# A change to a kernel

A Trainium2 kernel in raw Bass. Each change is traced through the code before it is run; then its result is given, and at the end why.

## The inputs

From the reference program:

~~~python
D_MODEL = 1024
BATCH = 1
SEQ = 1024
DEPTH = 1
HEAD_DIM = 64
HEADS_PER_GROUP = 4
DILATION_GROUPS = ((128, 1), (512, 4), (2048, 16))
N_GROUPS = len(DILATION_GROUPS)
ATTN_WIDTH = N_GROUPS * HEADS_PER_GROUP * HEAD_DIM
ATTN_OUT = HEADS_PER_GROUP * HEAD_DIM
ROPE_THETA = 500000.0
ROPE_DIM = HEAD_DIM // 4
NEG_BIG = -1e30
HYENA_WIDTH = D_MODEL // 2
HYENA_ORDER = 2
HYENA_EMB = 33
HYENA_BANDS = (HYENA_EMB - 1) // 2
HYENA_FILTER_HIDDEN = 64
HYENA_SHORT = 3
HYENA_DECAY_SHORT_PCT = 0.3
HYENA_DECAY_LONG_PCT = 1.5
HYENA_DECAY_TARGET = 1e-2
HYENA_FILTER_INIT = 0.05
PEER_HEADS = 8
PEER_NKEYS = 128
PEER_EXPERTS = PEER_NKEYS * PEER_NKEYS
PEER_KEY_DIM = 128
PEER_TOPK = 16
PEER_CHUNK = 128
N_BRANCH = 2
IN_WIDTH = (HYENA_ORDER + 1) * HYENA_WIDTH + 3 * ATTN_WIDTH + N_BRANCH * D_MODEL
DN_ALPHA = (2.0 * DEPTH) ** 0.25
DN_BETA = (8.0 * DEPTH) ** -0.25
ADA_INIT = 0.2
LN_EPS = 1e-5
kernel_name = 'hybrid_hyena_dilated_attn_peer_encoder'
def setup_inputs(seed: int = 0) -> dict:
    key = jax.random.key(seed)
    ks = jax.random.split(key, 32)
    f32 = jnp.float32
    def nrm(k, shape, scale):
        return jax.random.normal(k, shape, f32) * scale
    L, D, HW, HFH = DEPTH, D_MODEL, HYENA_WIDTH, HYENA_FILTER_HIDDEN
    return {
        'x': nrm(ks[0], (BATCH, SEQ, D), 1.0),
        'c': nrm(ks[1], (BATCH, D), 1.0),
        'positions': jnp.broadcast_to(jnp.arange(SEQ, dtype=jnp.int32)[None, :], (BATCH, SEQ)),
        'w_ada': nrm(ks[2], (L, D, 6 * D), ADA_INIT * D ** -0.5),
        'b_ada': nrm(ks[3], (L, 6 * D), 0.02),
        'w_in': nrm(ks[4], (L, D, IN_WIDTH), D ** -0.5),
        'hy_conv_w': nrm(ks[5], (L, HYENA_SHORT, 3 * HW), HYENA_SHORT ** -0.5),
        'hy_conv_b': nrm(ks[6], (L, 3 * HW), 0.02),
        'hy_f1_w': nrm(ks[7], (L, HYENA_EMB, HFH), HYENA_EMB ** -0.5),
        'hy_f1_b': nrm(ks[8], (L, HFH), 0.1),
        'hy_f1_freq': 1.0 + nrm(ks[9], (L, HFH), 0.01),
        'hy_f2_w': nrm(ks[10], (L, HFH, HFH), HFH ** -0.5),
        'hy_f2_b': nrm(ks[11], (L, HFH), 0.1),
        'hy_f2_freq': 1.0 + nrm(ks[12], (L, HFH), 0.01),
        'hy_f3_w': nrm(ks[13], (L, HFH, 2 * HYENA_ORDER * HW), HYENA_FILTER_INIT * HFH ** -0.5),
        'hy_bias': nrm(ks[14], (L, HYENA_ORDER, HW), 1.0),
        'w_branch_hyena': nrm(ks[15], (L, HW, D), HW ** -0.5),
        'w_branch_attn': nrm(ks[16], (L, ATTN_OUT, D), ATTN_OUT ** -0.5),
        'w_out': nrm(ks[17], (L, D, D), DN_BETA * D ** -0.5),
        'ln1_g': 1.0 + nrm(ks[18], (L, D), 0.01),
        'ln1_b': nrm(ks[19], (L, D), 0.01),
        'peer_wq': nrm(ks[20], (L, D, PEER_HEADS * 2 * PEER_KEY_DIM), D ** -0.5),
        'peer_keys': nrm(ks[21], (L, PEER_HEADS, 2, PEER_NKEYS, PEER_KEY_DIM), PEER_KEY_DIM ** -0.5),
        'peer_u': nrm(ks[22], (L, PEER_EXPERTS, D), D ** -0.5),
        'peer_v': nrm(ks[23], (L, PEER_EXPERTS, D), DN_BETA),
        'ln2_g': 1.0 + nrm(ks[24], (L, D), 0.01),
        'ln2_b': nrm(ks[25], (L, D), 0.01),
    }
def setup_inputs(seed=0):
    import zlib
    import numpy as np
    out = dict(_drawn_inputs(seed))
    spreads = {}
    factors = {'hy_f1_freq': 7.466, 'hy_f2_freq': 7.204, 'ln2_g': 5.715, 'ln2_b': 5.61}
    for name, (base, spread) in spreads.items():
        noise = np.random.default_rng([zlib.crc32(name.encode()), seed]).standard_normal(out[name].shape)
        drawn = base * np.exp(spread * noise) if base else spread * noise
        out[name] = jnp.asarray(drawn.astype(out[name].dtype))
    for name, factor in factors.items():
        out[name] = (out[name] * factor).astype(out[name].dtype)
    return out
~~~

## The kernel

This version passes the check below. Parts that the changes do not touch are left out, as marked.

~~~python
import math
from contextlib import ExitStack
import numpy as np
import concourse.bass as bass
from concourse import mybir
F32 = mybir.dt.float32
F32R = mybir.dt.float32r
F16 = mybir.dt.float16
I32 = mybir.dt.int32
U32 = mybir.dt.uint32
ALU = mybir.AluOpType
ACT = mybir.ActivationFunctionType
AX = mybir.AxisListType.X
P = 128
SEQ = 1024
D = 1024
KT = D // P
HALF = 512
HW = 512
HEADS = 12
HD = 64
SLOTS = 4
ROPE = 8
PH = 8
NK = 128
TOPK = 16
# ... lines 27 to 32 left out
QC = 384
# ... lines 34 to 37 left out
        self.eng, self.sem, self.base, self.n = eng, sem, 0, 0
    def link(self, ins, K=None):
# ... lines 40 to 54 left out
def product3(nc, out, w, x, first, last):
    nc.tensor.matmul(out, w[0], x[0], start=first, stop=False)
    nc.tensor.matmul(out, w[0], x[1], start=False, stop=False)
    return nc.tensor.matmul(out, w[1], x[0], start=False, stop=last)
# ... lines 59 to 63 left out
    def sem(name):
        used.append(nc.alloc_semaphore(name=prefix + name))
        return used[-1]
# ... lines 67 to 76 left out
    for part in TWO_PI:
        chain.link(v.scalar_tensor_tensor(out=x, in0=turns, scalar=-part, in1=x, op0=ALU.mult, op1=ALU.add))
    chain.link(v.tensor_scalar(x, x, -3.1415925, 3.1415925, ALU.max, ALU.min))
ADA_BUFS = 2
def stage_setup(nc, S, K, T):
    ctx = ExitStack()
    with ctx:
        sb = lambda n, s, d=F32: ctx.enter_context(nc.sbuf_tensor("su_" + n, s, d))
        sem = cleared_sems(nc, ctx, "su_")
# ... lines 86 to 96 left out
        ps = ctx.enter_context(nc.psum_tensor("su_ps", [P, 2, HALF], F32))
# ... lines 98 to 182 left out
def stage_spectra(nc, S, K, T):
    ctx = ExitStack()
    with ctx:
        sb = lambda n, s, d=F32: ctx.enter_context(nc.sbuf_tensor("sp_" + n, s, d))
        sem = cleared_sems(nc, ctx, "sp_")
# ... lines 188 to 196 left out
        ps = ctx.enter_context(nc.psum_tensor("sp_ps", [P, 8, HALF], F32))
# ... lines 198 to 200 left out
        stored = [sem(f"stored{k}") for k in range(2)]
# ... lines 202 to 385 left out
def stage_qkv(nc, S, K, T):
    ctx = ExitStack()
    with ctx:
        sb = lambda n, s, d=F32: ctx.enter_context(nc.sbuf_tensor("pj_" + n, s, d))
        sem = cleared_sems(nc, ctx, "pj_")
        XS, QN, PK, ROT = 4, QKV // QC, 2, 2 * ROPE
        GH = QC // HD
        RN = 4 * KT
        u_h, u_l, qk = K["u_h"], K["u_l"], K["qk"]
        xk = sb("xk", [P, XS, SEQ])
        w = sb("w", [P, KT, QC])
        w_h, w_l = sb("w_h", [P, 2, KT, QC], F32R), sb("w_l", [P, 2, KT, QC], F32R)
        flat = xk[:, :, :].rearrange("p a b -> p (a b)")
        rows = flat[:, 0:4 * QC].rearrange("p (a b) -> p a b", b=QC)
        tmp = flat[:, 2 * SEQ:2 * SEQ + 4 * GH * ROT].rearrange("p (a b c d) -> p a b c d", a=2, b=2, d=ROT)
        qps = ctx.enter_context(nc.psum_tensor("pj_qps", [P, 4, HALF], F32))
        tps = ctx.enter_context(nc.psum_tensor("pj_tps", [P, 4, HALF], F32))
        x_in = [sem(f"x_in{k}") for k in range(XS)]
        w_in = [sem(f"w_in{k}") for k in range(KT // PK)]
        stored = [sem(f"stored{k}") for k in range(4)]
        chain_s, u_ok, u_hi, u_lo, w_hi, w_ok = sem("chain"), sem("u_ok"), sem("u_hi"), sem("u_lo"), sem("w_hi"), sem("w_ok")
        qmm, act_q, dve_q, rot, t_mm, t_out = sem("qmm"), sem("act_q"), sem("dve_q"), sem("rot"), sem("t_mm"), sem("t_out")
        block = ctx.enter_context(nc.Block())
        PIECES = KT // PK
# ... lines 410 to 449 left out
                    last = nc.tensor.transpose(tps[:, i % 4, a * P:(a + 1) * P], rows[:, i % 4, a * P:(a + 1) * P], K["ident"][:, :])
# ... lines 451 to 503 left out
            def low(k):
                dve.wait_ge(u_hi, k + 1)
                v.tensor_tensor(u_l[:, k, :], xk[:, k % XS, :], u_h[:, k, :].bitcast(F32), ALU.subtract).then_inc(u_lo, 1)
# ... lines 507 to 545 left out
NEAR_KEYS = 256
CLASS_KEYS = 128 + 256
NEAR_ROW = SLOTS * HD + 2 * SLOTS
def stage_mix(nc, S, K, T):
    ctx = ExitStack()
    with ctx:
        sb = lambda n, s, d=F32: ctx.enter_context(nc.sbuf_tensor("at_" + n, s, d))
        sem = cleared_sems(nc, ctx, "at_")
        u_h, u_l, qk = K["u_h"], K["u_l"], K["qk"]
        ya = sb("ya", [P, 2, SEQ])
        w = sb("w", [P, KT, P])
        w_h, w_l = sb("w_h", [P, 2, KT, P], F32R), sb("w_l", [P, 2, KT, P], F32R)
# ... lines 558 to 573 left out
        v_near_in, w_hi, w_ok, cmm, c_out = sem("v_near_in"), sem("w_hi"), sem("w_ok"), sem("cmm"), sem("c_out")
# ... lines 575 to 579 left out
        w_in = sem("w_in")
# ... lines 581 to 583 left out
        s_mm, s_used, top_ok, s_ok, p_ok, small_in = (sem(n) for n in ("s_mm", "s_used", "top_ok", "s_ok", "p_ok", "small_in"))
# ... lines 585 to 588 left out
        U = 2 * SLOTS
        NEAR = 2 * KT
        UNITS, HALVES = NEAR + 4 * U, 2 * CM_TILES
        CUT = 256
        part = lambda n: ((n - NEAR) // U, (n - NEAR) % U // SLOTS, (n - NEAR) % SLOTS)
# ... lines 594 to 675 left out
        def _(pe):
            def project(m):
                c, h = divmod(m, 2)
                if h == 0:
                    pe.wait_ge(w_ok, c + 1)
                if m >= 2:
                    pe.wait_ge(c_out, m - 1)
                cut = slice(h * HALF, (h + 1) * HALF)
                for k in range(KT):
                    last = product3(nc, cps[:, h, :], (w_h[:, c % 2, k, :], w_l[:, c % 2, k, :]),
                                    (u_h[:, k, cut], u_l[:, k, cut]), k == 0, k == KT - 1)
                last.then_inc(cmm, 1)
            def scores(n):
                if n:
                    hold(pe, K, s_used, n)
                if n < NEAR:
                    t = n // 2
                    for e in range(2):
                        rows = slice(HD * e, HD * e + HD)
# ... lines 695 to 700 left out
                rows = slice(HD * (hs % 2), HD * (hs % 2) + HD)
# ... lines 702 to 715 left out
                    last = nc.tensor.transpose(tps[:, i // 2, i % 2 * P:(i % 2 + 1) * P], prob[:, i * P:(i + 1) * P], K["ident"][:, :])
                last.then_inc(t_mm, 1)
            def values(n):
# ... lines 719 to 724 left out
                if n < NEAR:
                    t = n // 2
                    first = 0 if t == 0 else 9 if t == KT - 1 else t + 1
# ... lines 728 to 746 left out
                    last = nc.tensor.transpose(ytps[:, c * P:(c + 1) * P], y[:, g % 2, c * P:(c + 1) * P], K["ident"][:, :])
# ... lines 748 to 763 left out
        def _(act):
            def expo(n):
                act.wait_ge(s_ok, n + 1)
                if n < NEAR:
                    for e in range(2):
                        cut = prob[:, e * NEAR_KEYS:(e + 1) * NEAR_KEYS]
# ... lines 770 to 780 left out
            def put_c(m):
                c, h = divmod(m, 2)
                s, cut = c % 2, slice(h * HALF, (h + 1) * HALF)
# ... lines 784 to 830 left out
        def _(dve):
# ... lines 832 to 871 left out
            def normalise(n):
# ... lines 873 to 879 left out
                row = near[:, r % 2, b, :]
# ... lines 881 to 923 left out
def stage_hyena(nc, S, K, T):
    ctx = ExitStack()
    with ctx:
        sb = lambda n, s, d=F32: ctx.enter_context(nc.sbuf_tensor("hy_" + n, s, d))
        sem = cleared_sems(nc, ctx, "hy_")
        yh, xg, v_in = K["yh"], K["xg"], K["v_in"]
        FT = KT // 2
        TS = 6
# ... lines 932 to 938 left out
        ps = ctx.enter_context(nc.psum_tensor("hy_ps", [P, 8, HALF], F32))
# ... lines 940 to 947 left out
        PIECES = 8 * FT
        parity = lambda t: t.rearrange("p (t b) -> p b t", b=2)
        turned = lambda tt: ps[:, (tt + 4) % 8, :]
# ... lines 951 to 973 left out
        def _(pool):
# ... lines 975 to 984 left out
            for o in range(2):
                first = o * PIECES + TS
# ... lines 987 to 998 left out
        def _(pe):
# ... lines 1000 to 1006 left out
            def forward(o, j, a, b):
                g = o * PIECES + 4 * j + 2 * b + a
                await_tab(g)
                for i in range(FT):
                    tt = b * FT + i
                    cut = slice(i * P, (i + 1) * P)
# ... lines 1013 to 1135 left out
def stage_merge(nc, S, K, T):
    ctx = ExitStack()
    with ctx:
        sb = lambda n, s, d=F32: ctx.enter_context(nc.sbuf_tensor("me_" + n, s, d))
        sem = cleared_sems(nc, ctx, "me_")
        NH, NY = 4, 6
        y_h, y_l = sb("y_h", [P, NY, SEQ], F32R), sb("y_l", [P, NY, SEQ], F32R)
        w = sb("w", [P, 2, NY, P])
        w_h, w_l = sb("w_h", [P, 2, NY, P], F32R), sb("w_l", [P, 2, NY, P], F32R)
# ... lines 1145 to 1149 left out
        ps = ctx.enter_context(nc.psum_tensor("me_ps", [P, 8, HALF], F32))
        w_in = [sem(f"w_in{k}") for k in range(2)]
        g_in = [sem(f"g_in{k}") for k in range(2)]
        y_hi, y_lo, w_hi, w_ok, mm, g_ok, m_ok, chain_s = (sem(n) for n in (
# ... lines 1154 to 1180 left out
        def _(pe):
            pe.sem_inc(mm, 4)
            pe.wait_ge(y_lo, NY)
            with pe.Fori(0, KT // 2) as i:
                for s in range(2):
# ... lines 1186 to 1188 left out
                    for a, (lo, hi) in enumerate(((0, NH), (NH, NY))):
                        for h in range(2):
                            cut = slice(h * HALF, (h + 1) * HALF)
# ... lines 1192 to 1212 left out
        def _(dve):
# ... lines 1214 to 1217 left out
            for c in range(NY):
                dve.wait_ge(y_hi, c + 1)
                v.tensor_tensor(y_l[:, c, :], src[c], y_h[:, c, :].bitcast(F32), ALU.subtract).then_inc(y_lo, 1)
            with dve.Fori(0, KT // 2) as i:
                ch.loop(i, 2 * 3)
                for s in range(2):
                    n = 2 * i + s
                    dve.wait_ge(g_ok, n + 1)
                    for a in range(2):
                        dve.wait_ge(mm, 2 * n + 5 + a)
                        ch.link(v.tensor_tensor(tmp[:, a, :], ps[:, 4 * s + 2 * a:4 * s + 2 * a + 2, :].rearrange("p a b -> p (a b)"),
                                                gate[:, s, a, :], ALU.mult))
                    ch.link(v.tensor_tensor(K["merged"][:, bass.ds(n, 1), :][:, 0, :], tmp[:, 0, :], tmp[:, 1, :], ALU.add))
                    v.sem_inc(m_ok, 1)
                    dve.wait_ge(wo_hi, n + 1)
                    v.tensor_tensor(K["wo_l"][:, bass.ds(n, 1), :][:, 0, :], wo[:, s, :],
                                    K["wo_h"][:, bass.ds(n, 1), :][:, 0, :].bitcast(F32), ALU.subtract).then_inc(wo_lo, 1)
            ch.done(KT // 2)
def layer_norm(nc, ch, K, sq, norm, row, stats, gain, base):
    v = nc.vector
    for h in range(2):
        v.bn_stats(stats[:, 6 * h:6 * h + 6], row[:, h * HALF:(h + 1) * HALF]).then_inc(ch.sem, 1)
        ch.n += 1
    hold(ch.eng, K, ch.sem, ch.base + ch.n)
    v.bn_aggr(stats[:, 12:14], stats[:, 0:12]).then_inc(ch.sem, 1)
    ch.n += 1
    ch.eng.wait_ge(ch.sem, ch.base + ch.n)
    v.tensor_scalar(stats[:, 13:14], stats[:, 13:14], EPS, None, ALU.add).then_inc(sq, 1)
    ch.eng.wait_ge(*norm)
    ch.link(v.reciprocal(stats[:, 15:16], stats[:, 14:15]))
    ch.link(v.scalar_tensor_tensor(out=row, in0=row, scalar=stats[:, 12:13], in1=gain, op0=ALU.subtract, op1=ALU.mult))
    return v.scalar_tensor_tensor(out=row, in0=row, scalar=stats[:, 15:16], in1=base, op0=ALU.mult, op1=ALU.add)
def stage_out(nc, S, K, T):
    ctx = ExitStack()
# ... lines 1252 to 1283 stand in the diff
        def _(pe):
            def project(n):
                s = n % 2
                pe.wait_ge(m_lo, n + 1)
                pe.wait_ge(x_used, n + 1)
                for h in range(2):
                    for k in range(KT):
                        last = product3(nc, ps[:, 2 * s + h, :], (m_h[:, n, k, :], m_l[:, n, k, :]),
                                        (w_h[:, k, h * HALF:(h + 1) * HALF], w_l[:, k, h * HALF:(h + 1) * HALF]),
                                        k == 0, k == KT - 1)
                last.then_inc(mm, 1)
            def turn(n):
                s = n % 2
                pe.wait_ge(row_ok, n + 1)
# ... lines 1298 to 1304 stand in the diff
            project(0)
            project(1)
            for n in range(2, KT):
                project(n)
                turn(n - 2)
            turn(KT - 2)
            turn(KT - 1)
# ... lines 1312 to 1327 stand in the diff
                                                tps[:, 2 * s + k // 4, (k % 4) * P:(k % 4 + 1) * P], ACT.Identity,
# ... lines 1329 to 1354 stand in the diff
    with ctx:
        sb = lambda n, s, d=F32: ctx.enter_context(nc.sbuf_tensor("qu_" + n, s, d))
# ... lines 1357 to 1363 stand in the diff
        sc = K["sel"][:, :, :].rearrange("p a t -> p (a t)")[:, 0:2 * KT * NK].rearrange("p (s a k) -> p s a k", s=2, a=KT)
        spare = sb("spare", [P, EARLY, NK])
# ... lines 1366 to 1375 stand in the diff
            "ut_hi", "ut_ok", "a_mm", "gelu_ok", "picked_ok", "chain"))
# ... lines 1377 to 1386 stand in the diff
                sp.dma_start(ut[:, a % 2, :, :], T["utab"][a]).then_inc(ut_in[a % 2], 16)
            for k in range(2):
                sp.wait_ge(ut_in[k], 32)
# ... lines 1390 to 1402 stand in the diff
                                        ALU.subtract).then_inc(ut_ok, 1)
        @block.tensor
# ... lines 1405 to 1421 stand in the diff
                hold(pe, K, q_dve, n + 3)
                hold(pe, K, s_act, n + 1)
                hold(pe, K, s_dve, n + 1)
                for tt in range(KT):
                    last = nc.tensor.matmul(sps[:, 2 * s + tt // 4, (tt % 4) * P:(tt % 4 + 1) * P],
                                            q[:, s, tt * P:(tt + 1) * P], keys[:, bass.ds(n, 1), :][:, 0, :],
                                            start=True, stop=True)
                last.then_inc(s_mm, 1)
            for n in range(GATHERED):
                for k in range(KT):
# ... lines 1432 to 1438 stand in the diff
                project(1, 2 * i + 1)
                match(0, 2 * i)
                project(0, 2 * i + 2)
                match(1, 2 * i + 1)
            project(1, HP - 1)
            def ahead(a):
                pe.wait_ge(ut_ok, a + 1)
# ... lines 1446 to 1453 stand in the diff
            match(1, HP - 1)
            ahead(1)
        @block.scalar
        def _(act):
            act.sem_inc(q_act, 2)
            act.sem_inc(s_act, 2)
            for s in range(2):
                act.sem_inc(stored[s], 16)
# ... lines 1462 to 1468 stand in the diff
                nc.scalar.activation(q[:, s, 0:HALF], qps[:, 2 * s, :], ACT.Copy).then_inc(q_act, 1)
            def put(s, n):
                hold(act, K, s_mm, n + 3)
                if n >= 2:
                    act.wait_ge(picked_ok, n - 1)
                nc.scalar.activation(sc[:, s, 0:EARLY, :], sps[:, 2 * s, :].rearrange("p (a k) -> p a k", k=NK),
                                     ACT.Copy).then_inc(s_act, 1)
# ... lines 1476 to 1487 stand in the diff
                high(n % 2, n + 2, n // 2 + 1)
                if n >= 1:
                    put(1 - n % 2, n - 1)
                take(1 - n % 2, n + 1)
            def split(a):
                act.wait_ge(ut_in[a % 2], 16 * (a // 2 + 1))
                nc.scalar.activation(ut_h[a][:, :, :], ut[:, a % 2, :, :], ACT.Copy).then_inc(ut_hi, 1)
            def gelu(a):
                for h in range(2):
                    act.wait_ge(a_mm, 2 * a + h + 1)
                    nc.scalar.activation(gelu_a[:, a, h * DH:(h + 1) * DH], qps[:, 2 * a + h, 0:DH], ACT.Gelu).then_inc(gelu_ok, 1)
            split(0)
            split(1)
            put(1, HP - 3)
            take(1, HP - 1)
            put(0, HP - 2)
            split(HEAD)
            gelu(0)
            put(1, HP - 1)
# ... lines 1507 to 1511 left out
            for s in range(2):
                act.wait_ge(stored[s], 16 * (HP // 2 + 1))
        @block.vector
        def _(dve):
# ... lines 1516 to 1526 stand in the diff
            def take(s, n):
                dve.wait_ge(mm, 2 * n + 6)
                dve.wait_ge(s_mm, n + 1)
                v.tensor_copy(q[:, s, HALF:SEQ], qps[:, 2 * s + 1, :]).then_inc(q_dve, 1)
            def put(s, n):
                hold(dve, K, s_mm, n + 3)
                dve.wait_ge(stored[s], 16 * (n // 2 + 1))
                v.tensor_copy(sc[:, s, EARLY:KT, :], sps[:, 2 * s + 1, :].rearrange("p (a k) -> p a k", k=NK)).then_inc(s_dve, 1)
            def pick(s, n):
                dve.wait_ge(s_act, n + 3)
# ... lines 1537 to 1559 left out
PICKS = PH * TOPK
# ... lines 1561 to 1565 left out
GATHERED = 2
DENSE = SEQ - GATHERED * P
DT = DENSE // P
DH = DENSE // 2
# ... lines 1570 to 1572 left out
SOON = 120
# ... lines 1574 to 1582 left out
    return bass.IndirectOffsetOnAxis(ap=K["pick"][:, q % GATHERED, p:p + 1], axis=0)
def stage_select(nc, S, K, T):
    ctx = ExitStack()
    with ctx:
        sb = lambda n, s, d=F32: ctx.enter_context(nc.sbuf_tensor("se_" + n, s, d))
        sem = lambda n: ctx.enter_context(nc.semaphore("se_" + n))
        HP = 2 * PH
        sc = sb("sc", [P, 2, HP, NK])
# ... lines 1591 to 1599 left out
        places = sb("places", [P, 2, PICKS], F16)
        steps, hit = sb("steps", [P, 2, TOPK, PICKS], F16), sb("hit", [P, 2, TOPK, PICKS], F16)
        got = [K["big"][:, r, :] for r in (0, 1, 2, 3, 6, 7)]
# ... lines 1603 to 1608 stand in the diff
        tps = ctx.enter_context(nc.psum_tensor("se_tps", [P, 3 * P], F32))
        sc_in = [sem(f"sc_in{k}") for k in range(2)]
        small, chain_s, e_in, e_ok, pick_ok, sel_ok, t_mm, t_ok = (sem(n) for n in (
# ... lines 1612 to 1626 left out
        def split_of(a):
            return (HEAD + a) % SPLITS
# ... lines 1629 to 1631 left out
        def _(sp):
# ... lines 1633 to 1642 left out
            sp.dma_start(steps[:, :, :, :].rearrange("p a j x -> p (a j x)"), T["steps"].partition_broadcast(P)).then_inc(small, 16)
# ... lines 1644 to 1653 left out
        def _(pool):
            def low(n):
                pool.wait_ge(ut_hi, n + 1)
                nc.gpsimd.tensor_tensor(ut_l[split_of(n)][:, :, :], ut[:, n % 2, :, :], ut_h[split_of(n)][:, :, :].bitcast(F32),
                                        ALU.subtract).then_inc(ut_ok, 1)
# ... lines 1659 to 1670 left out
            low(AT * KT)
        @block.tensor
        def _(pe):
            def turn_picks(n):
# ... lines 1675 to 1677 left out
                for a in range(3):
                    last = nc.tensor.transpose(tps[:, a * P:(a + 1) * P], sel[:, n % 2, a, :], K["ident"][:, :])
                last.then_inc(t_mm, 1)
            for a in range(AT * KT):
                pe.wait_ge(ut_ok, a + 1)
                for h in range(2):
                    if a >= 2:
# ... lines 1685 to 1692 stand in the diff
        @block.scalar
        def _(act):
            def split(a):
# ... lines 1696 to 1698 left out
                nc.scalar.activation(ut_h[split_of(a)][:, :, :], ut[:, a % 2, :, :], ACT.Copy).then_inc(ut_hi, 1)
# ... lines 1700 to 1702 left out
            def put_picks(n):
                act.wait_ge(t_mm, n + 1 - GATHERED)
                nc.scalar.activation(K["sel"][:, :, (n - GATHERED) * P:(n - GATHERED + 1) * P],
                                     tps[:, :].rearrange("p (a t) -> p a t", t=P), ACT.Copy).then_inc(t_ok, 1)
# ... lines 1707 to 1729 left out
        def _(dve):
# ... lines 1731 to 1758 left out
            def tokens(n):
# ... lines 1760 to 1766 left out
                part = lambda t, r, a: t[:, r, 8 * a:8 * a + 8]
# ... lines 1768 to 1788 left out
                first = cv[:, :, 0:1].to_broadcast([P, PH, TOPK])
# ... lines 1790 to 1836 left out
def stage_gates(nc, S, K, T):
    ctx = ExitStack()
    with ctx:
        sb = lambda n, s, d=F32: ctx.enter_context(nc.sbuf_tensor("ga_" + n, s, d))
        sem = lambda n: ctx.enter_context(nc.semaphore("ga_" + n))
        G = 4
# ... lines 1843 to 1846 left out
        first = sb("first", [P, 4, 2, G, NK], F16)
        second = sb("second", [P, 4, G, NK], F16)
        flat = K["big"][:, :, :].rearrange("p a b -> p (a b)")
        wide = [K["edge"][:, :].rearrange("p (b t) -> p b t", t=TW), flat[:, 0:NK * TW].rearrange("p (b t) -> p b t", t=TW)]
# ... lines 1851 to 1856 stand in the diff
        aps = ctx.enter_context(nc.psum_tensor("ga_aps", [P, 4, HALF], F32))
        chain_s, f_ok, mm, act_out = (sem(n) for n in ("chain", "f_ok", "mm", "act_out"))
        shares_ok, hot_ok, coef_ok = sem("shares_ok"), sem("hot_ok"), sem("coef_ok")
        ut_hi, ut_ok, a_mm, gelu_ok, dot_ok = (sem(n) for n in ("ut_hi", "ut_ok", "a_mm", "gelu_ok", "dot_ok"))
        stored = [sem(f"stored{k}") for k in range(2)]
# ... lines 1862 to 1865 left out
        TURNS = 1
# ... lines 1867 to 1870 left out
        ROWS = (GATHERED * PICKS - SOON) // TURNS
# ... lines 1872 to 1874 left out
        PIECES = 4
        assert TILES % 2 == 0 and GROUPS % BLOCK == 0 and ROWS % SLOTS_G == 0
        def split_of(n):
            return (FIRST + n) % SPLITS
# ... lines 1879 to 1885 left out
        def _(sp):
# ... lines 1887 to 1891 left out
            sp.wait_ge(stored[0], 16 * PIECES * (BLOCKS // 2))
# ... lines 1893 to 1895 left out
            sp.wait_ge(stored[1], 16 * PIECES * (BLOCKS // 2 - 1))
# ... lines 1897 to 1907 left out
        def _(pe):
            pe.sem_inc(mm, 4)
            pe.sem_inc(a_mm, 4)
            for i in range(TURNS):
                for q in range(TILES):
                    n, s = TILES * i + q, q % 2
                    pe.wait_ge(ut_ok, n + 3)
                    todo = list(groups_beside(q))
                    for h in range(2):
# ... lines 1917 to 1924 stand in the diff
                            pe.wait_ge(f_ok, m + 1)
                            pe.wait_ge(act_out, m + 1)
                            for t in range(G):
                                for part in range(2):
                                    last = nc.tensor.matmul(ps[:, e, t * NK:(t + 1) * NK], second[:, e, t, :],
                                                            first[:, e, part, t, :], start=part == 0, stop=part == 1)
                            last.then_inc(mm, 1)
        @block.scalar
        def _(act):
# ... lines 1934 to 1937 left out
            def split(n):
# ... lines 1939 to 1941 left out
                nc.scalar.activation(ut_h[split_of(n)][:, :, :], ut[:, n % 2, :, :], ACT.Copy).then_inc(ut_hi, 1)
# ... lines 1943 to 1948 left out
            def gelu(a, n, h):
                act.wait_ge(a_mm, 2 * n + h + 5)
                nc.scalar.activation(gelu_a[:, a, h * DH:(h + 1) * DH], aps[:, 2 * a + h, 0:DH], ACT.Gelu).then_inc(gelu_ok, 1)
# ... lines 1952 to 2006 left out
        def _(dve):
# ... lines 2008 to 2036 left out
            def low(n):
                dve.wait_ge(ut_hi, n)
                v.tensor_tensor(ut_l[split_of(n)][:, :, :], ut[:, n % 2, :, :], ut_h[split_of(n)][:, :, :].bitcast(F32),
                                ALU.subtract).then_inc(ut_ok, 1)
# ... lines 2041 to 2055 left out
def stage_values(nc, S, K, T, out):
    ctx = ExitStack()
    with ctx:
        sb = lambda n, s, d=F32: ctx.enter_context(nc.sbuf_tensor("va_" + n, s, d))
        sem = lambda n: ctx.enter_context(nc.semaphore("va_" + n))
# ... lines 2061 to 2067 left out
        got = sb("rows", [P, SLOTS_G, D])
        coef = K["dots"]
        x1, mix = sb("x1", [P, 2, D]), K["edge"][:, 2 * D + 4 * DENSE:3 * D + 4 * DENSE]
        stats = sb("stats", [P, KT, 16])
        ln = vt
# ... lines 2073 to 2077 left out
        ln_in, x1_used, var_ok, root_ok, row_ok, stored, chain_s = (sem(n) for n in (
# ... lines 2079 to 2084 left out
        rows = lambda t, n: t.rearrange("(a p) n -> a p n", p=P)[n]
        half = lambda h: slice(h * HALF, (h + 1) * HALF)
        vrows = T["vtab"].rearrange("i j d -> (i j) d")
        STAY = DT // 2
# ... lines 2089 to 2120 left out
        def _(pool):
# ... lines 2122 to 2136 left out
            for n in range(KT - 1):
# ... lines 2138 to 2140 left out
                row = sums[:, last_order[n], :]
                nc.gpsimd.tensor_tensor(row, row, ln[:, 1, :], ALU.add).then_inc(row_ok, 1)
        @block.tensor
        def _(pe):
            pe.sem_inc(group_mm, 2)
            def part(s, t, tt, h, first, last, into=None):
# ... lines 2147 to 2210 left out
        def _(act):
# ... lines 2212 to 2242 left out
            def scale_row(n):
                act.wait_ge(gain_ok, n + 1)
                row = sums[:, last_order[n], :]
# ... lines 2246 to 2252 left out
        def _(dve):
# ... lines 2254 to 2273 left out
            def add_sums(g, j):
                hold(dve, K, f_mm, STAY * g + j + 1)
                row = sums[:, GATHERED + STAY + j, :]
# ... lines 2277 to 2366 left out
def build(nc, T, out, stages=None):
    S = {}
    def dram(name, shape, dt=F32):
        S[name] = nc.dram_tensor("scratch_" + name, shape, dt, kind="Internal").ap()
# ... lines 2371 to 2380 left out
    with ctx:
        K = {}
        def keep(name, shape, dt=F32):
            K[name] = ctx.enter_context(nc.sbuf_tensor("k_" + name, shape, dt))
        K["v_in"] = [ctx.enter_context(nc.semaphore(f"v_in{k}")) for k in range(4)]
        K["passed"] = ctx.enter_context(nc.semaphore("passed"))
        K["head_stored"] = [ctx.enter_context(nc.semaphore(f"head_stored{k}")) for k in range(HEAD)]
        K["last_gates"] = [ctx.enter_context(nc.semaphore(f"last_gates{k}")) for k in range(3)]
# ... lines 2389 to 2394 left out
        with early:
# ... lines 2396 to 2399 left out
            for part in ("h", "l"):
                K["h2_" + part] = early.enter_context(nc.sbuf_tensor("k_h2_" + part, [P, HALF], F32R))
                K["f3p_" + part] = early.enter_context(nc.sbuf_tensor("k_f3p_" + part, [P, 2, 2, HW], F32R))
            K["silu"] = early.enter_context(nc.sbuf_tensor("k_silu", [P, KT], F32))
            K["decay"] = early.enter_context(nc.sbuf_tensor("k_decay", [P, KT, HW], F32))
            K["tab"] = early.enter_context(nc.sbuf_tensor("k_tab", [P, 2, 2, 2, KT, P], F32R))
            K["wada"] = early.enter_context(nc.sbuf_tensor("k_wada", [P, ADA_BUFS, 2 * D], F32))
            stage_setup(nc, S, K, T)
            stage_spectra(nc, S, K, T)
        keep("big", [P, KT, SEQ])
        K["yh"] = [K["big"][:, a, :] for a in (0, 1, 6, 7)]
        with (nc.sbuf_tensor("k_u1_h", [P, KT, SEQ], F32R) as u_h, nc.sbuf_tensor("k_u1_l", [P, KT, SEQ], F32R) as u_l,
              nc.sbuf_tensor("k_qk", [P, HEADS - KT, SEQ], F32) as qk):
            K["u_h"], K["u_l"] = u_h, u_l
            K["qk"] = [K["big"][:, a, :] for a in range(KT)] + [qk[:, a, :] for a in range(HEADS - KT)]
            stage_qkv(nc, S, K, T)
            stage_mix(nc, S, K, T)
# ... lines 2417 to 2432 stand in the diff
                K["sel"] = sel
                with nc.sbuf_tensor("k_ut", [P, 2, KT, P], F32) as ut, \
                        nc.sbuf_tensor("k_ut_h", [P, 2, KT, P], F32R) as ut_h, \
# ... lines 2436 to 2447 stand in the diff
                        K[n] = [late.enter_context(nc.semaphore(f"{n}{k}")) for k in range(2)]
                    cut = lambda lo, width: K["edge"][:, lo:lo + 2 * width].rearrange("p (s d) -> p s d", s=2)
                    K["vt"], K["c"], K["wt"] = cut(0, D), cut(2 * D, DENSE), cut(2 * D + 2 * DENSE, DENSE)
# ... lines 2451 to 2455 left out
def layouts(x, c, positions, w_ada, b_ada, w_in, hy_conv_w, hy_conv_b, hy_f1_w, hy_f1_b, hy_f1_freq,
# ... lines 2457 to 2471 left out
    low = np.arange(HALF)
# ... lines 2473 to 2479 left out
    def two_parts(a):
        bits = a.view(np.uint32)
        high = ((bits + 0x7FF + ((bits >> 12) & 1)) & np.uint32(0xFFFFF000)).view(f)
# ... lines 2483 to 2531 left out
        "wq": tiles(peer_wq[0], P), "keysT": peer_keys[0].reshape(2 * PH, NK, P).transpose(0, 2, 1),
# ... lines 2533 to 2542 left out
    arrays, T = {}, {}
# ... lines 2544 to 2546 left out
        T[name] = nc.dram_tensor("in_" + name, a.shape, mybir.dt.from_np(a.dtype), kind="ExternalInput").ap()
# ... lines 2548 to 2550 left out
~~~

## The check

Each version is built for the chip and then run in the instruction-level simulator with its race detector on. The run must end, and the outputs must be finite and agree with the reference within bounds. A version can fail by a data race, a semaphore race, a deadlock, NaN or inf, wrong values, a read of memory that it has not written, or a refusal by the build. The simulator fills memory that was never written with NaN and refuses most reads of bytes that still belong to an earlier tile.

## Change 1, to the kernel above

~~~diff
--- before.py
+++ after.py
@@ -1252,32 +1252,45 @@
     with ctx:
         sb = lambda n, s, d=F32: ctx.enter_context(nc.sbuf_tensor("ou_" + n, s, d))
         sem = cleared_sems(nc, ctx, "ou_")
+        ROWS = 3
         w_h, w_l = K["wo_h"], K["wo_l"]
-        m_h, m_l = sb("m_h", [P, KT, KT, P], F32R), sb("m_l", [P, KT, KT, P], F32R)
+        m_h, m_l = K["u_h"], K["u_l"]
+        u_h, u_l = K["u_h"], K["u_l"]
         ln = sb("ln", [P, 2, D])
-        x, row = sb("x", [P, 2, D]), sb("row", [P, 2, D])
-        stats = sb("stats", [P, 16])
+        x, row = sb("x", [P, 2, D]), sb("row", [P, ROWS, D])
+        stats = sb("stats", [P, 2, 16])
         ps = ctx.enter_context(nc.psum_tensor("ou_ps", [P, 4, HALF], F32))
         tps = ctx.enter_context(nc.psum_tensor("ou_tps", [P, 4, HALF], F32))
         x_in = [sem(f"x_in{k}") for k in range(2)]
-        stored = [sem(f"stored{k}") for k in range(2)]
+        stored = [sem(f"stored{k}") for k in range(ROWS)]
         ln_in, m_hi, m_lo, mm, chain_s = (sem(n) for n in ("ln_in", "m_hi", "m_lo", "mm", "chain"))
         x_used, var_ok, root_ok, row_ok, turned, u_ok = (sem(n) for n in ("x_used", "var_ok", "root_ok", "row_ok", "turned", "u_ok"))
+        u_hi, u_lo = sem("u_hi"), sem("u_lo")
         block = ctx.enter_context(nc.Block())
         rows = lambda t, n: t.rearrange("(a p) n -> a p n", p=P)[n]
         tokens = lambda n: slice(n * P, (n + 1) * P)
         @block.sync
         def _(sp):
-            for n in range(KT):
+            def load_x(n):
                 if n >= 2:
                     sp.wait_ge(x_used, n + 1)
                 sp.dma_start(x[:, n % 2, :], rows(T["x"], n)).then_inc(x_in[n % 2], 16)
-                if n == 1:
-                    sp.dma_start(ln[:, :, :], T["ln"][0:2, :].partition_broadcast(P)).then_inc(ln_in, 16)
+            load_x(0)
+            load_x(1)
+            sp.dma_start(ln[:, :, :], T["ln"][0:2, :].partition_broadcast(P)).then_inc(ln_in, 16)
+            sp.dma_start(K["wq"][:, :, :], T["wq"][0]).then_inc(K["wq_in"][0], 16)
+            for n in range(KT):
+                if n + 2 < KT:
+                    load_x(n + 2)
+                sp.wait_ge(row_ok, n + 1)
+                sp.dma_start(rows(S["x1"], n), row[:, n % ROWS, :]).then_inc(stored[n % ROWS], 16)
+            for s in range(ROWS):
+                sp.wait_ge(stored[s], 16 * len(range(s, KT, ROWS)))
         @block.gpsimd
         def _(pool):
-            for n in range(KT):
+            for n in range(1, KT):
                 pool.wait_ge(m_hi, n + 1)
+                pool.wait_ge(m_lo, n)
                 nc.gpsimd.tensor_tensor(m_l[:, n, :, :], K["merged"][:, :, tokens(n)], m_h[:, n, :, :].bitcast(F32),
                                         ALU.subtract).then_inc(m_lo, 1)
         @block.tensor
@@ -1298,7 +1311,7 @@
                 pe.wait_ge(u_ok, n + 1)
                 for k in range(KT):
                     last = nc.tensor.transpose(tps[:, 2 * s + k // 4, (k % 4) * P:(k % 4 + 1) * P],
-                                               row[:, s, k * P:(k + 1) * P], K["ident"][:, :])
+                                               row[:, n % ROWS, k * P:(k + 1) * P], K["ident"][:, :])
                 last.then_inc(turned, 1)
             pe.sem_inc(mm, 2)
             pe.sem_inc(turned, 2)
@@ -1312,16 +1325,17 @@
         @block.scalar
         def _(act):
             act.sem_inc(u_ok, 2)
-            for s in range(2):
-                act.sem_inc(stored[s], 16)
             for n in range(KT):
                 nc.scalar.activation(m_h[:, n, :, :], K["merged"][:, :, tokens(n)], ACT.Copy).then_inc(m_hi, 1)
+            def root(n):
+                act.wait_ge(var_ok, n + 1)
+                nc.scalar.activation(stats[:, n % 2, 14:15], stats[:, n % 2, 13:14], ACT.Sqrt).then_inc(root_ok, 1)
+            root(0)
+            root(1)
             for n in range(KT):
                 s = n % 2
-                act.wait_ge(var_ok, n + 1)
-                nc.scalar.activation(stats[:, 14:15], stats[:, 13:14], ACT.Sqrt).then_inc(root_ok, 1)
-                act.wait_ge(row_ok, n + 1)
-                act.dma_start(rows(S["x1"], n), row[:, s, :]).then_inc(stored[s], 16)
+                if n + 2 < KT:
+                    root(n + 2)
                 act.wait_ge(turned, n + 3)
                 for k in range(KT):
                     last = nc.scalar.activation(K["u2"][:, k, tokens(n)],
@@ -1329,26 +1343,38 @@
                                                 bias=K["ada_col"][:, 2 * KT + k:2 * KT + k + 1],
                                                 scale=K["ada_col"][:, 3 * KT + k:3 * KT + k + 1])
                 last.then_inc(u_ok, 1)
-            for s in range(2):
-                act.wait_ge(stored[s], 16 * (KT // 2 + 1))
+                act.wait_ge(u_ok, n + 3)
+                nc.scalar.activation(u_h[:, n, :, :], K["u2"][:, :, tokens(n)], ACT.Copy).then_inc(u_hi, 1)
         @block.vector
         def _(dve):
             v = nc.vector
             ch = Chain(dve, chain_s)
             dve.sem_inc(x_used, 2)
+            dve.wait_ge(m_hi, 1)
+            v.tensor_tensor(m_l[:, 0, :, :], K["merged"][:, :, tokens(0)], m_h[:, 0, :, :].bitcast(F32),
+                            ALU.subtract).then_inc(m_lo, 1)
             dve.wait_ge(ln_in, 16)
+            def low(n):
+                dve.wait_ge(u_hi, n + 1)
+                v.tensor_tensor(u_l[:, n, :, :], K["u2"][:, :, tokens(n)], u_h[:, n, :, :].bitcast(F32),
+                                ALU.subtract).then_inc(u_lo, 1)
             for n in range(KT):
                 s = n % 2
-                r = row[:, s, :]
+                r = row[:, n % ROWS, :]
                 dve.wait_ge(mm, n + 3)
-                dve.wait_ge(turned, n + 1)
-                dve.wait_ge(stored[s], 16 * (n // 2 + 1))
+                if n >= ROWS:
+                    dve.wait_ge(turned, n + 3 - ROWS)
+                    dve.wait_ge(stored[n % ROWS], 16 * (n // ROWS))
                 ch.link(v.tensor_tensor(r, ps[:, 2 * s:2 * s + 2, :].rearrange("p a b -> p (a b)"),
                                         K["ada_row"][:, 0:2, :].rearrange("p a b -> p (a b)"), ALU.mult))
                 dve.wait_ge(x_in[s], 16 * (n // 2 + 1))
                 ch.link(v.scalar_tensor_tensor(out=r, in0=x[:, s, :], scalar=ALPHA, in1=r, op0=ALU.mult, op1=ALU.add))
                 v.sem_inc(x_used, 1)
-                layer_norm(nc, ch, K, var_ok, (root_ok, n + 1), r, stats, ln[:, 0, :], ln[:, 1, :]).then_inc(row_ok, 1)
+                layer_norm(nc, ch, K, var_ok, (root_ok, n + 1), r, stats[:, s, :], ln[:, 0, :], ln[:, 1, :]).then_inc(row_ok, 1)
+                if n >= 3:
+                    low(n - 3)
+            for n in range(KT - 3, KT):
+                low(n)
 EARLY = 4
 def stage_query(nc, S, K, T):
     ctx = ExitStack()
@@ -1357,7 +1383,9 @@
         sem = lambda n: ctx.enter_context(nc.semaphore("qu_" + n))
         HP = 2 * PH
         u_h, u_l = K["u_h"], K["u_l"]
-        w = sb("w", [P, 2, KT, P])
+        w = [K["wq"], sb("w", [P, KT, P])]
+        seen = lambda t, k, cut: t[:, cut.start // P:cut.stop // P, k, :]
+        by_tile = lambda t: t.rearrange("p (a b) -> p a b", b=P)
         w_h, w_l = sb("w_h", [P, 2, KT, P], F32R), sb("w_l", [P, 2, KT, P], F32R)
         keys = sb("keys", [P, HP, NK])
         q = sb("q", [P, 2, SEQ])
@@ -1366,10 +1394,10 @@
         kv, ki = K["kv"], K["ki"]
         qps = ctx.enter_context(nc.psum_tensor("qu_qps", [P, 4, HALF], F32))
         sps = ctx.enter_context(nc.psum_tensor("qu_sps", [P, 4, HALF], F32))
-        w_in = [sem(f"w_in{k}") for k in range(2)]
+        w_in = K["wq_in"]
         stored = [sem(f"stored{k}") for k in range(2)]
-        keys_in, u_hi, u_lo, w_hi, w_ok, mm, q_act, q_dve, s_mm, s_act, s_dve, back_mm, back_ok = (sem(n) for n in (
-            "keys_in", "u_hi", "u_lo", "w_hi", "w_ok", "mm", "q_act", "q_dve", "s_mm", "s_act", "s_dve", "back_mm", "back_ok"))
+        keys_in, w_hi, w_ok, mm, q_act, q_dve, s_mm, s_act, s_dve, back_mm, back_ok = (sem(n) for n in (
+            "keys_in", "w_hi", "w_ok", "mm", "q_act", "q_dve", "s_mm", "s_act", "s_dve", "back_mm", "back_ok"))
         ut, ut_h, ut_l, gelu_a = K["ut"], K["ut_h"], K["ut_l"], K["gelu_a"]
         ut_in = [sem(f"ut_in{k}") for k in range(2)]
         ut_hi, ut_ok, a_mm, gelu_ok, picked_ok, chain_s = (sem(n) for n in (
@@ -1377,10 +1405,11 @@
         block = ctx.enter_context(nc.Block())
         @block.sync
         def _(sp):
-            with sp.Fori(0, HP // 2) as i:
+            sp.dma_start(w[1][:, :, :], T["wq"][1]).then_inc(w_in[1], 16)
+            with sp.Fori(1, HP // 2) as i:
                 for s in range(2):
                     sp.wait_ge(w_ok, 2 * i + s + 1)
-                    sp.dma_start(w[:, s, :, :], T["wq"][bass.ds(2 * i + s, 1)][0]).then_inc(w_in[s], 16)
+                    sp.dma_start(w[s][:, :, :], T["wq"][bass.ds(2 * i + s, 1)][0]).then_inc(w_in[s], 16)
             for a in range(2 * HEAD):
                 if a >= HEAD:
                     sp.wait_ge(ut_ok, a - HEAD + 1)
@@ -1390,13 +1419,16 @@
         @block.gpsimd
         def _(pool):
             pool.sem_inc(w_ok, 2)
-            pool.wait_ge(w_hi, 1)
             pool.dma_start(keys[:, :, :], T["keysT"].rearrange("h e k -> e h k")).then_inc(keys_in, 16)
-            with pool.Fori(0, HP // 2) as i:
+            def weight_low(s, n):
+                pool.wait_ge(w_hi, n + 1)
+                nc.gpsimd.tensor_tensor(w_l[:, s, :, :], w[s][:, :, :], w_h[:, s, :, :].bitcast(F32),
+                                        ALU.subtract).then_inc(w_ok, 1)
+            pool.wait_ge(w_ok, 3)
+            weight_low(1, 1)
+            with pool.Fori(1, HP // 2) as i:
                 for s in range(2):
-                    pool.wait_ge(w_hi, 2 * i + s + 1)
-                    nc.gpsimd.tensor_tensor(w_l[:, s, :, :], w[:, s, :, :], w_h[:, s, :, :].bitcast(F32),
-                                            ALU.subtract).then_inc(w_ok, 1)
+                    weight_low(s, 2 * i + s)
             for a in range(HEAD + 1):
                 pool.wait_ge(ut_hi, a + 1)
                 nc.gpsimd.tensor_tensor(ut_l[a][:, :, :], ut[:, a % 2, :, :], ut_h[a][:, :, :].bitcast(F32),
@@ -1405,17 +1437,15 @@
         def _(pe):
             pe.sem_inc(mm, 4)
             pe.sem_inc(s_mm, 2)
-            def project(s, n, first=False):
+            def project(s, n):
                 hold(pe, K, w_ok, n + 3)
                 hold(pe, K, q_act, n + 1)
                 hold(pe, K, q_dve, n + 1)
                 for h in range(2):
                     cut = slice(h * HALF, (h + 1) * HALF)
-                    if first:
-                        pe.wait_ge(u_lo, KT * (h + 1))
                     for k in range(KT):
-                        last = product3(nc, qps[:, 2 * s + h, :], (w_h[:, s, k, :], w_l[:, s, k, :]),
-                                        (u_h[:, k, cut], u_l[:, k, cut]), k == 0, k == KT - 1)
+                        last = product3(nc, by_tile(qps[:, 2 * s + h, :]), (w_h[:, s, k, :], w_l[:, s, k, :]),
+                                        (seen(u_h, k, cut), seen(u_l, k, cut)), k == 0, k == KT - 1)
                     last.then_inc(mm, 1)
             def match(s, n):
                 hold(pe, K, q_act, n + 3)
@@ -1432,7 +1462,7 @@
                     last = nc.tensor.transpose(sps[:, 2 * n + k // 4, (k % 4) * P:(k % 4 + 1) * P],
                                                K["u2"][:, k, n * P:(n + 1) * P], K["ident"][:, :])
                 last.then_inc(back_mm, 1)
-            project(0, 0, first=True)
+            project(0, 0)
             pe.wait_ge(keys_in, 16)
             pe.wait_ge(back_ok, GATHERED)
             with pe.Fori(0, HP // 2 - 1) as i:
@@ -1446,8 +1476,8 @@
                 for h in range(2):
                     cut = dense_half(h)
                     for k in range(KT):
-                        last = product3(nc, qps[:, 2 * a + h, 0:DH], (ut_h[a][:, k, :], ut_l[a][:, k, :]),
-                                        (u_h[:, k, cut], u_l[:, k, cut]), k == 0, k == KT - 1)
+                        last = product3(nc, by_tile(qps[:, 2 * a + h, 0:DH]), (ut_h[a][:, k, :], ut_l[a][:, k, :]),
+                                        (seen(u_h, k, cut), seen(u_l, k, cut)), k == 0, k == KT - 1)
                     last.then_inc(a_mm, 1)
             match(0, HP - 2)
             ahead(0)
@@ -1462,7 +1492,7 @@
             def high(s, n, i):
                 act.wait_ge(w_in[s], 16 * (i + 1))
                 act.wait_ge(mm, 2 * n + 2)
-                nc.scalar.activation(w_h[:, s, :, :], w[:, s, :, :], ACT.Copy).then_inc(w_hi, 1)
+                nc.scalar.activation(w_h[:, s, :, :], w[s][:, :, :], ACT.Copy).then_inc(w_hi, 1)
             def take(s, n):
                 act.wait_ge(mm, 2 * n + 5)
                 act.wait_ge(s_mm, n + 1)
@@ -1476,12 +1506,7 @@
                 act.wait_ge(s_dve, n + 3)
                 act.dma_start(S["scores"].rearrange("a p h k -> p a h k")[:, :, n, :],
                               sc[:, s, EARLY:KT, :]).then_inc(stored[s], 16)
-            for h in range(2):
-                cut = slice(h * HALF, (h + 1) * HALF)
-                for k in range(KT):
-                    nc.scalar.activation(u_h[:, k, cut], K["u2"][:, k, cut], ACT.Copy).then_inc(u_hi, 1)
-                    if (h, k) == (0, KT // 2):
-                        high(0, 0, 0)
+            high(0, 0, 0)
             high(1, 1, 0)
             take(0, 0)
             for n in range(HP - 2):
@@ -1516,11 +1541,8 @@
             v = nc.vector
             dve.sem_inc(q_dve, 2)
             dve.sem_inc(s_dve, 2)
-            for h in range(2):
-                cut = slice(h * HALF, (h + 1) * HALF)
-                for k in range(KT):
-                    dve.wait_ge(u_hi, KT * h + k + 1)
-                    v.tensor_tensor(u_l[:, k, cut], K["u2"][:, k, cut], u_h[:, k, cut].bitcast(F32), ALU.subtract).then_inc(u_lo, 1)
+            dve.wait_ge(w_hi, 1)
+            v.tensor_tensor(w_l[:, 0, :, :], w[0][:, :, :], w_h[:, 0, :, :].bitcast(F32), ALU.subtract).then_inc(w_ok, 1)
             for n in range(GATHERED):
                 dve.wait_ge(back_mm, n + 1)
                 v.tensor_copy(K["u_row"][:, n, :], sps[:, 2 * n:2 * n + 2, :].rearrange("p a b -> p (a b)")).then_inc(back_ok, 1)
@@ -1603,6 +1625,8 @@
         e, tot = sb("e", [P, 2, PH, TOPK]), sb("tot", [P, 2, PH])
         sel = sb("sel", [P, 2, 3, PICKS])
         u_h, u_l = K["u_h"], K["u_l"]
+        seen = lambda t, k, cut: t[:, cut.start // P:cut.stop // P, k, :]
+        by_tile = lambda t: t.rearrange("p (a b) -> p a b", b=P)
         ut, ut_h, ut_l = K["ut"], K["ut_h"], K["ut_l"]
         gelu_a = K["gelu_a"]
         aps = ctx.enter_context(nc.psum_tensor("se_aps", [P, 4, HALF], F32))
@@ -1685,8 +1709,8 @@
                         pe.wait_ge(gelu_ok, 2 * a + h - 3)
                     cut = dense_half(h)
                     for k in range(KT):
-                        last = product3(nc, aps[:, 2 * (a % 2) + h, 0:DH], (ut_h[split_of(a)][:, k, :], ut_l[split_of(a)][:, k, :]),
-                                        (u_h[:, k, cut], u_l[:, k, cut]), k == 0, k == KT - 1)
+                        last = product3(nc, by_tile(aps[:, 2 * (a % 2) + h, 0:DH]), (ut_h[split_of(a)][:, k, :], ut_l[split_of(a)][:, k, :]),
+                                        (seen(u_h, k, cut), seen(u_l, k, cut)), k == 0, k == KT - 1)
                     last.then_inc(a_mm, 1)
                 if a in TURN_AFTER:
                     turn_picks(TURN_AFTER.index(a))
@@ -1851,6 +1875,8 @@
         more = sb("rows", [P, 2, D])
         got = [more[:, 0, :], more[:, 1, :], flat[:, NK * TW:NK * TW + D], flat[:, NK * TW + D:NK * TW + 2 * D]]
         u_h, u_l = K["u_h"], K["u_l"]
+        seen = lambda t, k, cut: t[:, cut.start // P:cut.stop // P, k, :]
+        by_tile = lambda t: t.rearrange("p (a b) -> p a b", b=P)
         ut, ut_h, ut_l = K["ut"], K["ut_h"], K["ut_l"]
         gelu_a = K["gelu_a"]
         ps = ctx.enter_context(nc.psum_tensor("ga_ps", [P, 4, HALF], F32))
@@ -1917,8 +1943,8 @@
                         pe.wait_ge(gelu_ok, 2 * n + h + 1)
                         cut = dense_half(h)
                         for k in range(KT):
-                            last = product3(nc, aps[:, 2 * s + h, 0:DH], (ut_h[split_of(n)][:, k, :], ut_l[split_of(n)][:, k, :]),
-                                            (u_h[:, k, cut], u_l[:, k, cut]), k == 0, k == KT - 1)
+                            last = product3(nc, by_tile(aps[:, 2 * s + h, 0:DH]), (ut_h[split_of(n)][:, k, :], ut_l[split_of(n)][:, k, :]),
+                                            (seen(u_h, k, cut), seen(u_l, k, cut)), k == 0, k == KT - 1)
                         last.then_inc(a_mm, 1)
                         for b in (todo[:-1], todo[-1:])[h]:
                             m, e = GROUPS * i + b, b % 4
@@ -2417,16 +2443,20 @@
         K["xg"], K["ya"] = K["big"][:, 2:6, :], K["big"][:, 2:4, :]
         K["merged"] = K["u2"] = K["sums"] = K["big"]
         stage_hyena(nc, S, K, T)
-        with nc.sbuf_tensor("k_wo_h", [P, KT, D], F32R) as wo_h, nc.sbuf_tensor("k_wo_l", [P, KT, D], F32R) as wo_l:
-            K["wo_h"], K["wo_l"] = wo_h, wo_l
-            stage_merge(nc, S, K, T)
-            stage_out(nc, S, K, T)
         late = ctx.enter_context(ExitStack())
+        K["wq_in"] = [late.enter_context(nc.semaphore(f"wq_in{k}")) for k in range(2)]
+        query_weight, out_weights = ExitStack(), ExitStack()
+        K["wq"] = query_weight.enter_context(nc.sbuf_tensor("k_wq", [P, KT, P], F32, side="right"))
+        for part in ("h", "l"):
+            K["wo_" + part] = out_weights.enter_context(nc.sbuf_tensor("k_wo_" + part, [P, KT, D], F32R, side="right"))
+        stage_merge(nc, S, K, T)
         keep("pick", [P, GATHERED, PICKS], U32)
         keep("share", [P, GATHERED, PICKS])
         keep("dots", [P, GATHERED, PICKS])
-        with nc.sbuf_tensor("k_u_h", [P, KT, SEQ], F32R) as u_h, nc.sbuf_tensor("k_u_l", [P, KT, SEQ], F32R) as u_l:
+        with nc.sbuf_tensor("k_u_h", [P, KT, KT, P], F32R) as u_h, nc.sbuf_tensor("k_u_l", [P, KT, KT, P], F32R) as u_l:
             K["u_h"], K["u_l"] = u_h, u_l
+            with out_weights:
+                stage_out(nc, S, K, T)
             with nc.sbuf_tensor("k_u_row", [P, GATHERED, D], F32) as u_row, nc.sbuf_tensor("k_sel", [P, 3, DENSE], F32) as sel, \
                     nc.sbuf_tensor("k_iota", [P, NK], F32) as iota:
                 K["u_row"], K["iota"] = u_row, iota
@@ -2436,12 +2466,13 @@
                         nc.sbuf_tensor("k_ut_l", [P, 2, KT, P], F32R) as ut_l, \
                         nc.sbuf_tensor("k_gelu_a", [P, 2, DENSE], F32) as gelu_a:
                     K["ut"], K["gelu_a"] = ut, gelu_a
-                    K["ut_h"] = [ut_h[:, 0, :, :], ut_h[:, 1, :, :], u_h[:, :, 0:P]]
-                    K["ut_l"] = [ut_l[:, 0, :, :], ut_l[:, 1, :, :], u_l[:, :, 0:P]]
+                    K["ut_h"] = [ut_h[:, 0, :, :], ut_h[:, 1, :, :], u_h[:, 0, :, :]]
+                    K["ut_l"] = [ut_l[:, 0, :, :], ut_l[:, 1, :, :], u_l[:, 0, :, :]]
                     with nc.sbuf_tensor("k_kv", [P, EARLY, 2 * PH, TOPK], F32) as kv, \
                             nc.sbuf_tensor("k_ki", [P, EARLY, 2 * PH, TOPK], U32) as ki:
                         K["kv"], K["ki"] = kv, ki
-                        stage_query(nc, S, K, T)
+                        with query_weight:
+                            stage_query(nc, S, K, T)
                         stage_select(nc, S, K, T)
                     K["edge"] = late.enter_context(nc.sbuf_tensor("k_edge", [P, NK * 48], F32, side="right"))
                     for n in ("c_in", "wt_in", "vt_in"):
~~~

### Trace

1. Hunks in diff order.
 - stage_out: `m_h, m_l` and `u_h, u_l` both name `K["u_h"]`, `K["u_l"]`; `row` gets 3 slots, `stats` 2; `stored` becomes three semaphores; `u_hi`, `u_lo` are new. SP loads x, ln and the first wq and stores x1. DVE makes `m_l` tile 0. ACT runs `root` two rows ahead and writes `u_h`; DVE writes `u_l` three rows late.
 - stage_query: `w` becomes `K["wq"]` plus one local buffer, `w_in` becomes `K["wq_in"]`, and the split of u2 goes. DVE makes `w_l` slot 0 for n=0, Pool the rest. Matmuls use `seen` and `by_tile`.
 - stage_select and stage_gates: the same views.
 - build: wq and wo sit on the right side, u_h/u_l become [P, KT, KT, P], pick/share/dots are kept earlier, and the third split buffer is `u_h[:, 0, :, :]`.

2. Is m_h tile n overwritten by u_h tile n too early? ACT writes `u_h[:, n, :, :]` after `act.wait_ge(turned, n + 3)`. With 2 pre-increments, that is turn(n) done. turn(n) waits `row_ok, n + 1`, which DVE reaches after `mm, n + 3`, so project(n) is finished. The other readers of m_h[n] (Pool, or DVE for n=0) increment m_lo, and project(n) waits `m_lo, n + 1`. `u_l[n]` is written after `u_hi, n + 1`, so it inherits the chain. Closed.

3. Does overwriting merged through u2 hit an unread tile? ACT issues all eight m_h copies before its first u2 write. m_l[n] was made from merged before project(n). u2 tokens(n) come after turn(n). The u_h copy reads u2 after `act.wait_ge(u_ok, n + 3)`, the eighth write's own increment, and DVE's low(n) follows u_hi. Closed.

4. m_lo now has two incrementers. DVE gives the first; Pool at n=1 waits `m_lo, 1`, at n=7 waits 7. Values 1 to 8 arrive in tile order, so `pe.wait_ge(m_lo, n + 1)` can only be met by the right tile. Closed.

5. Row ring by hand, n = 0 to 7 in slots 0,1,2,0,1,2,0,1.
 - n=3: DVE waits `turned` 3 (turn(0): 2+1) and stored[0] ≥ 16 (the store of row 0).
 - n=6: turned 6 (turn(3)) and stored[0] ≥ 32 (rows 0 and 3).
 - n=7: turned 7 (turn(4)) and stored[1] ≥ 32 (rows 1 and 4).
 The removed ACT pre-increment of 16 matches the new counts. SP's final waits are 48, 48, 32. Each wait asks for the full sum of the DMAs issued on it before the next is released: the store of row n+3 follows row_ok n+4, after that wait. Closed.

6. Can this order deadlock? PE: project 0, 1, 2, turn 0, project 3, turn 1. project(2) needs x_used 3, given by row 0.
 - ACT root(0), root(1) need var_ok 1 and 2; row 1 needs only root_ok 1. root(2) at n=0 needs row 2, which needs mm 5 from project(2) and x tile 2, loaded by SP after x_used 3. All precede turn(0)'s evacuation.
 - Row 3 needs turned 3, and root(3) follows ACT iteration 0. low(0) needs u_hi 1, from iteration 0 too. Row 4 needs turned 4, from turn(1) after project(3), which needs x_used 4 from row 1.
 - Middle: low(2) after row 5 needs u_hi 3, from ACT iteration 2, whose root(4) was fed by row 4. Last: low(5..7) follow row 7; ACT iterations 6 and 7 have no root.
 - SP at n issues load_x(n+2), which waits x_used n+3 (row n), then waits row_ok n+1; row n+1's x is already loaded. No cycle.

7. stats slots: row n+2 reuses the slot only after DVE has passed root_ok n+1, so ACT's read of column 13 is done. The last STT's read of column 15 and the later reciprocal are on DVE, with chained waits between. PSUM: project(n) waits x_used n+1, so banks 2s and 2s+1 were consumed by row n-2. Closed.

8. wq across the block boundary: SP issues wq tile 0 on `wq_in[0]` in stage_out. Its first reader is ACT high(0, 0, 0), waiting 16; DVE reads `w[0]` after `w_hi, 1`. The reload (i=1, s=0) waits w_ok 3: 2 from Pool plus DVE's 1. No wait asks for 1 or 2, so arrival order does not matter. Pool waits 3 before weight_low(1, 1), then n = 2..15. For n=2, high waits mm 6, so project 0 is done before w_h/w_l slot 0 is rewritten. At the end w_in[0] totals 8×16, as `n // 2 + 1` expects.

9. Views: half 0 gives u_h[:, 0:4, k, :], [P,4,128], against by_tile of 512 columns. DH = 384 over DENSE = 768 leaves three tiles per half; dense_half's body is left out, and GATHERED's 256 skipped tokens would give 2:5 and 5:8. The output remains one bank, contiguous. Dropping the u_lo wait leaves the reads to the boundary between the two blocks.

10. Third split buffer: ACT split(HEAD) writes u_h tile 0 after take(1, HP-1), which waits mm 2·15+5 = 35 = 4+30+1, the last projection's half 0. Half 1 reads tiles 4 to 7. Disjoint; closed.

11. Space. stage_out: big 32768, wo 65536, u 65536, ln 8192, x 8192, row 12288, stats 128, wq 4096, pick/share/dots 3072: 199808. ada_row needs at least two 512-wide rows per gate, 8192 for two; ident 512 and ada_col 128 make 208640. The Trainium skill puts the usable space at about 208 KiB. stage_merge: big 32768, wo 65536, y 49152, w 6144, w_h/w_l 12288, wo staging 8192, gate 16384, tmp 8192, wq 4096: 202752, with constants about 211600. Some allocations are left out, so that margin near 1.2 KiB is unproven. On the right, wo is freed before wq, and edge comes after wq: stack order holds.

12. Nothing traced fails. The riskiest access is u_h written over m_h, closed by `act.wait_ge(turned, n + 3)`. The remaining doubt is stage_merge's space. The forecast is a pass.

Verdict before the run: it passes the check (chance of passing: 80 in 100).

### Result

The version passed the check. It also gave the right result on a Trainium2 chip.

## Why change 1 passed

A near version deadlocked:

~~~text
DeadlockException: Deadlock detected!
simulate(): machine quiescent with 53 timeline(s) still parked — deadlock:
  core 0 I-10110: parked on SemWait { wait: SyncWait { sync_type: semaphore, id: 122, ant_name: Some("ou_x_used"), wait_mode: sem_ge_imm, wait_value: Some(6), wait_reg: None }, receive_overhead_ns: 29 }
  core 0 I-1012
~~~

From that version to this one:

~~~diff
--- before.py
+++ after.py
@@ -1272,12 +1272,15 @@
         @block.sync
         def _(sp):
-            for n in range(KT):
+            def load_x(n):
                 if n >= 2:
                     sp.wait_ge(x_used, n + 1)
                 sp.dma_start(x[:, n % 2, :], rows(T["x"], n)).then_inc(x_in[n % 2], 16)
-                if n == 1:
-                    sp.dma_start(ln[:, :, :], T["ln"][0:2, :].partition_broadcast(P)).then_inc(ln_in, 16)
+            load_x(0)
+            load_x(1)
+            sp.dma_start(ln[:, :, :], T["ln"][0:2, :].partition_broadcast(P)).then_inc(ln_in, 16)
             sp.dma_start(K["wq"][:, :, :], T["wq"][0]).then_inc(K["wq_in"][0], 16)
             for n in range(KT):
+                if n + 2 < KT:
+                    load_x(n + 2)
                 sp.wait_ge(row_ok, n + 1)
                 sp.dma_start(rows(S["x1"], n), row[:, n % ROWS, :]).then_inc(stored[n % ROWS], 16)
~~~

The place that could most easily break is the sync queue, which now both loads `x` and stores `x1`. DVE row n >= 3 waits `stored[n % ROWS]` before it increments `x_used`, so a later load depends on an earlier store.

The near version issued every load first. Its load of tile 5 waits `x_used` 6: 2 at the start plus rows 0 to 3. Row 3 waits `stored[0]` at 16, and that store of row 0 stood behind the loads on the same queue. `x_used` stops at 5, which is a cycle.

The message shows a wait for `ou_x_used` at 6. It names no engine; the sync load of tile 5 and the tensor queue's `project(5)` would both park at 6, so either is likely.

In this version `load_x(n + 2)` waits only for row n, and then `sp.wait_ge(row_ok, n + 1)` and the store of row n follow. Row 0's store is thus issued after `load_x(2)` (`x_used` 3) and `row_ok` 1, neither of which needs a store. The rule comes from the code: a queue runs its waits in order, and each wait must need only work issued without it. The chip run also gave the right result.

The trace in hindsight. Step 6's sync-queue bullet decided it, together with the `stored` counts in step 5; step 6 left the `stored` edge itself out of its cycle check. One phrase in step 6 is false: "row 1 needs only root_ok 1". Row 1 passes `root_ok` 1 to start after row 0, but its own `layer_norm` waits `(root_ok, n + 1)`, which is 2; root(1) supplies it after `var_ok` 2, so no cycle arises.

Steps 7, 9 and 11 rested partly on left-out lines: the body of `link`, `dense_half` and the block boundary, and some allocations. The result settles that the build finds space, the open doubt of step 11.

To carry over. When loads and stores are moved onto one in-order queue, check each load's wait for a path through a consumer that waits on a store still behind it on that queue, and run it at the first trip where the ring of rows is reused.
